# A change to a kernel

A Trainium2 kernel in Tile. Each change is traced through the code before it is run; then its result is given, and at the end why.

## The inputs

From the reference program:

~~~python
D_MODEL = 1024
BATCH = 1
SEQ = 1024
DEPTH = 1
N_MEM = 256
MIX_WIDTH = D_MODEL
POOL_WIDTH = MIX_WIDTH // 2
POOL_GROUPS = 4
POOL_GROUP_DIM = POOL_WIDTH // POOL_GROUPS
POOL_WINDOWS = (2, 4, 8, 16)
GLA_VALUE_WIDTH = MIX_WIDTH - POOL_WIDTH
GLA_KEY_WIDTH = GLA_VALUE_WIDTH // 2
GLA_HEADS = 4
GLA_DK = GLA_KEY_WIDTH // GLA_HEADS
GLA_DV = GLA_VALUE_WIDTH // GLA_HEADS
GLA_GATE_RANK = 16
GLA_GATE_NORMALIZER = 16.0
GLA_CHUNK = 64
OFF_Q = POOL_WIDTH
OFF_K = OFF_Q + GLA_KEY_WIDTH
OFF_V = OFF_K + GLA_KEY_WIDTH
OFF_G = OFF_V + GLA_VALUE_WIDTH
OFF_R = OFF_G + GLA_GATE_RANK
IN_PROJ_WIDTH = OFF_R + GLA_VALUE_WIDTH
XATTN_HEADS = 4
XATTN_HEAD_DIM = D_MODEL // XATTN_HEADS
D_FF = 2816
CONV_WIDTH = 3
EPS = 1e-6
kernel_name = 'hybrid_pool_gla_memxattn_convffn'
_drawn_inputs = setup_inputs
def setup_inputs(seed: int = 0) -> dict:
    key = jax.random.key(seed)
    ks = jax.random.split(key, 24)
    f32 = jnp.float32
    L = DEPTH
    def nrm(k, shape, scale):
        return jax.random.normal(k, shape, f32) * scale
    def gain(k, shape):
        return 1.0 + 0.05 * jax.random.normal(k, shape, f32)
    return {
        'x': jax.random.normal(ks[0], (BATCH, SEQ, D_MODEL), f32),
        'mem': jax.random.normal(ks[1], (BATCH, N_MEM, D_MODEL), f32),
        'norm_mix_w': gain(ks[2], (L, D_MODEL)),
        'w_in': nrm(ks[3], (L, D_MODEL, IN_PROJ_WIDTH), D_MODEL ** -0.5),
        'pool_w': nrm(ks[4], (L, POOL_GROUPS, POOL_GROUP_DIM, POOL_GROUP_DIM), POOL_GROUP_DIM ** -0.5),
        'pool_scale': 0.5 + 0.05 * jax.random.normal(ks[5], (L, POOL_WIDTH), f32),
        'gk_w2': nrm(ks[6], (L, GLA_GATE_RANK, GLA_KEY_WIDTH), GLA_GATE_RANK ** -0.5),
        'gk_b': nrm(ks[7], (L, GLA_KEY_WIDTH), 0.1),
        'gla_norm_w': gain(ks[8], (L, GLA_DV)),
        'w_out': nrm(ks[9], (L, MIX_WIDTH, D_MODEL), MIX_WIDTH ** -0.5),
        'norm_xattn_w': gain(ks[10], (L, D_MODEL)),
        'norm_mem_w': gain(ks[11], (L, D_MODEL)),
        'xattn_wq': nrm(ks[12], (L, D_MODEL, D_MODEL), D_MODEL ** -0.5),
        'xattn_wkv': nrm(ks[13], (L, D_MODEL, 2 * D_MODEL), D_MODEL ** -0.5),
        'xattn_wo': nrm(ks[14], (L, D_MODEL, D_MODEL), D_MODEL ** -0.5),
        'norm_ffn_w': gain(ks[15], (L, D_MODEL)),
        'ffn_w_up': nrm(ks[16], (L, D_MODEL, 2 * D_FF), D_MODEL ** -0.5),
        'ffn_conv_w': nrm(ks[17], (L, CONV_WIDTH, 2 * D_FF), CONV_WIDTH ** -0.5),
        'ffn_conv_b': nrm(ks[18], (L, 2 * D_FF), 0.01),
        'ffn_w_down': nrm(ks[19], (L, D_FF, D_MODEL), D_FF ** -0.5),
        'norm_final_w': gain(ks[20], (D_MODEL,)),
    }
def setup_inputs(seed=0):
    import zlib
    import numpy as np
    out = dict(_drawn_inputs(seed))
    spreads = {}
    factors = {'gk_b': 3.033,
     'norm_xattn_w': 8.0,
     'norm_mem_w': 7.453,
     'ffn_conv_b': 48.639,
     'norm_ffn_w': 8.0}
    for name, (base, spread) in spreads.items():
        noise = np.random.default_rng([zlib.crc32(name.encode()), seed]).standard_normal(out[name].shape)
        drawn = base * np.exp(spread * noise) if base else spread * noise
        out[name] = __import__('jax').numpy.asarray(drawn.astype(out[name].dtype))
    for name, factor in factors.items():
        out[name] = (out[name] * factor).astype(out[name].dtype)
    return out
~~~

## The kernel

This version passes the check below.

~~~python
from contextlib import ExitStack
import concourse.bass as bass
import concourse.tile as tile
from concourse import mybir
from concourse.masks import make_identity
from concourse._compat import with_exitstack
F32 = mybir.dt.float32
F32R = mybir.dt.float32r
AF = mybir.ActivationFunctionType
ALU = mybir.AluOpType
AX = mybir.AxisListType
PSUM = bass.MemoryType.PSUM
P = 128
T = 1024
D = 1024
KT = D // P
TB = 512
NB = T // TB
M = 256
DFF = 2816
NF = DFF // P
EPS = 1e-6
WINDOWS = (2, 4, 8, 16)
HALO = 16
OFF_Q, OFF_K, OFF_V, OFF_R = 512, 768, 1024, 1552
class Pair:
    def __init__(self, hi, lo):
        self.hi, self.lo = hi, lo
    def __getitem__(self, idx):
        return Pair(self.hi[idx], self.lo[idx])
@with_exitstack
def hybrid_layer(ctx: ExitStack, tc: tile.TileContext, x, mem, norm_mix_w, w_in, pool_w, pool_scale,
                 gk_w2, gk_b, gla_norm_w, w_out, norm_xattn_w, norm_mem_w, wq, wkv, wo,
                 norm_ffn_w, w_up, conv_w, conv_b, w_down, norm_final_w, out):
    nc = tc.nc
    const = ctx.enter_context(tc.tile_pool(name="const", bufs=1))
    big = ctx.enter_context(tc.tile_pool(name="big", bufs=40))
    wts = ctx.enter_context(tc.tile_pool(name="wts", bufs=4))
    tmp = ctx.enter_context(tc.tile_pool(name="tmp", bufs=6))
    small = ctx.enter_context(tc.tile_pool(name="small", bufs=8))
    first = ExitStack()
    mixc = first.enter_context(tc.tile_pool(name="mixc", bufs=1))
    psA = first.enter_context(tc.tile_pool(name="psA", bufs=5, space=PSUM))
    psB = first.enter_context(tc.tile_pool(name="psB", bufs=3, space=PSUM))
    uid = [0]
    def nm(s):
        uid[0] += 1
        return f"{s}{uid[0]}"
    def f4(*shape):
        return big.tile([P, *shape], F32, tag="big", name=nm("f"))
    def r4(*shape):
        return big.tile([P, *shape], F32R, tag="big", name=nm("r"))
    def t2(n=528):
        return tmp.tile([P, n], F32, tag="tmp", name=nm("t"))
    def sc(n):
        return small.tile([P, n], F32, tag="small", name=nm("s"))
    def bankA():
        return psA.tile([P, 512], F32, tag="psA", name=nm("pa"))
    def bankB():
        return psB.tile([P, 512], F32, tag="psB", name=nm("pb"))
    def mm3(ps, l, r, start, stop):
        nc.tensor.matmul(ps, l.hi, r.hi, start=start, stop=False)
        nc.tensor.matmul(ps, l.hi, r.lo, start=False, stop=False)
        nc.tensor.matmul(ps, l.lo, r.hi, start=False, stop=stop)
    def split(dst, src, scale=None):
        if scale is None:
            nc.scalar.activation(dst.hi, src, AF.Copy)
            nc.vector.tensor_tensor(dst.lo, src, dst.hi.bitcast(F32), ALU.subtract)
        else:
            nc.scalar.activation(dst.hi, src, AF.Copy, scale=scale)
            nc.vector.scalar_tensor_tensor(dst.lo, src, scale, dst.hi.bitcast(F32), ALU.mult, ALU.subtract)
    def cols(src, c0):
        return chunk((src[:, c0:c0 + P].rearrange("(k p) c -> p k c", p=P), KT, P))
    def rows(src, k0, nk, c0, n):
        return chunk((src[k0 * P:(k0 + nk) * P, c0:c0 + n].rearrange("(k p) c -> p k c", p=P), nk, n))
    def wunit(src, a, b):
        w = Pair(wts.tile([P, a, b], F32R, tag="whi", name=nm("wh")),
                 wts.tile([P, a, b], F32R, tag="wlo", name=nm("wl")))
        ia = nc.scalar.activation(w.hi, src, AF.Copy)
        ib = nc.vector.tensor_tensor(w.lo, src, w.hi.bitcast(F32), ALU.subtract)
        if starting:
            tc.keep_in_program_order(ia)
            tc.keep_in_program_order(ib)
        return w
    def chunk(spec):
        src, a, b = spec
        raw = []
        def unit(half):
            if half == 0:
                raw.append(wts.tile([P, a, b], F32, tag="wraw", bufs=2, name=nm("wr")))
                dma(raw[0], src)
            return wunit(raw[0][:, half * (a // 2):(half + 1) * (a // 2), :], a // 2, b)
        return [lambda: unit(0), lambda: unit(1)]
    class Stream:
        AHEAD = 2
        def __init__(self):
            self.make, self.units, self.pos = [], [], 0
        def load(self, upto):
            while len(self.units) < min(upto, len(self.make)):
                self.units.append(self.make[len(self.units)]())
        def take(self, ahead=AHEAD):
            self.load(self.pos + 1 + ahead)
            w, self.units[self.pos] = self.units[self.pos], None
            self.pos += 1
            return w
    ws = Stream()
    starting = [True]
    class Job:
        def __init__(self, specs, gen):
            self.specs, self.gen, self.done, self.open = specs, gen, False, False
    plan = []
    def job(specs, gen):
        j = Job(specs, gen)
        for c in specs:
            ws.make.extend(c)
        plan.append(j)
        return j
    def step():
        if not plan or not plan[0].open:
            return None
        j = plan[0]
        if not hasattr(j.gen, "__next__"):
            j.gen = j.gen()
        for cost in j.gen:
            return cost
        j.done = True
        plan.pop(0)
        return 0.0
    def fill(us):
        while us > 0:
            c = step()
            if c is None:
                return
            us -= c
    def finish(j):
        while not j.done:
            plan[0].open = True
            step()
    def weave(chain):
        for us in chain:
            fill(us)
    def proj_feat(ps, h, n=TB):
        for k in range(KT):
            if k % 4 == 0:
                w = ws.take()
            mm3(ps, w[:, k % 4, :], h.k(k), k == 0, k == KT - 1)
            yield n * 3 / 2400
    def proj_tok(banks, feat, nk, step_k, n):
        for kc in range(0, nk, step_k // 2):
            w = ws.take()
            for i, ps in enumerate(banks):
                for kk in range(step_k // 2):
                    a = feat.k(kc + kk)
                    mm3(ps, a[:, i * P:(i + 1) * P], w[:, kk, :], kc + kk == 0, kc + kk == nk - 1)
                    yield n * 3 / 2400
    class Feat:
        def __init__(self, n, nk=KT):
            self.per = 1024 // n
            self.hi = [r4(self.per, n) for _ in range(nk // self.per)]
            self.lo = [r4(self.per, n) for _ in range(nk // self.per)]
        def k(self, k):
            return Pair(self.hi[k // self.per][:, k % self.per, :], self.lo[k // self.per][:, k % self.per, :])
        def put(self, k0, nk, c0, n, src, scale=None):
            for j in range(0, nk, self.per):
                m = min(self.per, nk)
                t, o = (k0 + j) // self.per, (k0 + j) % self.per
                split(Pair(self.hi[t][:, o:o + m, c0:c0 + n], self.lo[t][:, o:o + m, c0:c0 + n]),
                      src[:, j:j + m, :], scale)
    class Parts:
        def __init__(self):
            self.parts = []
        def k(self, k):
            return self.parts[k // 2].k(k % 2)
    ident = const.tile([P, P], F32, name="ident")
    make_identity(nc, ident)
    halfneg = const.tile([P, 4], F32, name="halfneg")
    nc.gpsimd.memset(halfneg, -0.5)
    def dma(dst, src):
        ins = nc.sync.dma_start(out=dst, in_=src)
        if starting:
            tc.keep_in_program_order(ins)
    def bcast_row(src, q=nc.gpsimd):
        w = f4(D)
        ins = q.dma_start(out=w, in_=src.partition_broadcast(P))
        if starting:
            tc.keep_in_program_order(ins)
        return w
    def load_x(t):
        xt = f4(D)
        dma(xt, x[t * P:(t + 1) * P, :])
        return xt
    def normed(xt, wb):
        y = f4(D)
        ss = sc(1)
        nc.scalar.activation(y, xt, AF.Square, accum_out=ss)
        nc.gpsimd.tensor_scalar(ss, ss, 1.0 / D, EPS, ALU.mult, ALU.add)
        rs = sc(1)
        nc.gpsimd.tensor_tensor(rs, ss, halfneg[:, 0:1], ALU.pow)
        nc.vector.scalar_tensor_tensor(y, xt, rs, wb, ALU.mult, ALU.mult)
        return y
    def put_T(xn, feat, c0):
        for q in range(2):
            ps = bankB()
            for j in range(4):
                nc.tensor.transpose(ps[:, j * P:(j + 1) * P], xn[:, (4 * q + j) * P:(4 * q + j + 1) * P], ident)
            feat.put(4 * q, 4, c0, P, ps.rearrange("p (k c) -> p k c", k=4))
    def norm_feat(tiles, wb, feat):
        ahead = normed(tiles[0](), wb)
        yield 3.0
        for i in range(len(tiles)):
            xn = ahead
            if i + 1 < len(tiles):
                ahead = normed(tiles[i + 1](), wb)
            put_T(xn, feat, i * P)
            yield 2.5
    hmix = [None, None]
    vv, gl, kf, qf, rr, mixs = ([None, None] for _ in range(6))
    def vg_job(b):
        def gen():
            v = vv[b] = [f4(2, 512), f4(2, 512)]
            g = gl[b] = t2(64).rearrange("p (t c) -> p t c", t=4)
            for half in range(2):
                banks = [bankA() for _ in range(4)]
                yield from proj_tok([ps[:, 0:264] for ps in banks], hmix[b], KT, 4, 264)
                for i, ps in enumerate(banks):
                    vt = v[i // 2][:, i % 2, :]
                    if half == 0:
                        nc.scalar.activation(vt[:, 0:264], ps[:, 0:264], AF.Copy)
                    else:
                        nc.vector.tensor_copy(g[:, i, :], ps[:, 248:264])
                        nc.scalar.activation(vt[:, 264:512], ps[:, 0:248], AF.Copy)
        return job([rows(w_in, kc, 4, OFF_V + half * 264, 264) for half in range(2) for kc in (0, 4)], gen)
    def feat_job(src, c0, nf, h, evac, n=TB):
        def gen():
            for f in range(nf):
                ps = bankA()
                yield from proj_feat(ps[:, 0:n], h(), n)
                evac(f, ps[:, 0:n])
        return job([cols(src, c0 + f * P) for f in range(nf)], gen)
    def kq_job(b, off, dst):
        def evac(f, ps):
            if f == 0:
                dst[b] = f4(2, TB)
            nc.scalar.activation(dst[b][:, f, :], ps, AF.Copy)
        return feat_job(w_in, off, 2, lambda: hmix[b], evac)
    def r_job(b):
        def evac(f, ps):
            if f == 0:
                rr[b] = [f4(2, TB), f4(2, TB)]
            nc.scalar.activation(rr[b][f // 2][:, f % 2, :], ps, AF.Copy)
        return feat_job(w_in, OFF_R, 4, lambda: hmix[b], evac)
    def pool_mm(b, g, pooled):
        ps = bankB()
        nc.tensor.matmul(ps, poolw[:, g, :], pooled[:, 0:TB], start=True, stop=True)
        split(mixs[b].k(g), ps, pscale(g))
    def pool_job(b):
        def gen():
            pend = None
            for g, w in enumerate(WINDOWS):
                ps = bankA()
                yield from proj_feat(ps, hmix[b])
                pt = t2()
                nc.vector.tensor_copy(pt[:, 0:HALO], phalo[:, g, :])
                nc.scalar.activation(pt[:, HALO:], ps, AF.Copy)
                if b + 1 < NB:
                    nc.vector.tensor_copy(phalo[:, g, :], pt[:, TB:])
                s, o = pt, 0
                for j in range(g + 1):
                    d = 1 << j
                    o += d
                    s2 = t2()
                    nc.vector.tensor_tensor(s2[:, o:], s[:, o:], s[:, o - d:TB + HALO - d], ALU.add)
                    s = s2
                pooled = s2 = t2()
                nc.vector.scalar_tensor_tensor(pooled[:, 0:TB], s[:, HALO:], 1.0 / w, pt[:, HALO:], ALU.mult,
                                               ALU.subtract)
                if b == 0:
                    nc.vector.tensor_tensor(pooled[:, 0:w], s[:, HALO:HALO + w], invcnt[:, 0:w], ALU.mult)
                    nc.vector.tensor_tensor(pooled[:, 0:w], pooled[:, 0:w], pt[:, HALO:HALO + w], ALU.subtract)
                if pend:
                    pool_mm(*pend)
                    yield 0.9
                pend = (b, g, pooled)
            yield from spare(5.0)
            pool_mm(*pend)
        return job([cols(w_in, g * P) for g in range(4)], gen)
    def spare(us):
        return
        yield
    xres = [None] * 8
    def tok_job(src, feat, b, c0, n, reload=False):
        sk = 1024 // n
        def gen():
            banks = [bankA() for _ in range(4)]
            yield from proj_tok([ps[:, 0:n] for ps in banks], feat(), KT, sk, n)
            if reload:
                for i in range(4):
                    xres[4 * b + i] = load_x(4 * b + i)
            for i in range(4):
                xr = xres[4 * b + i][:, c0:c0 + n]
                nc.vector.tensor_tensor(xr, banks[i][:, 0:n], xr, ALU.add)
        return job([rows(src, kc, sk, c0, n) for kc in range(0, KT, sk)], gen)
    mem_t = Pair(None, None)
    att = {}
    def kmem_evac(f, ps):
        if f == 0:
            att["K"] = Feat(M)
        att["K"].put(f, 1, 0, M, ps.unsqueeze(1))
    def vmem_gen():
        V = att["V"] = [Pair(r4(D), r4(D)) for _ in range(2)]
        for half in range(2):
            banks = [bankA() for _ in range(2)]
            yield from proj_tok(banks, att["m"], KT, 2, 512)
            for i in range(2):
                split(V[i][:, half * 512:(half + 1) * 512], banks[i])
    hx, oo = [None, None], [None, None]
    def q_job(b, hd):
        def evac(f, ps):
            if f == 0:
                att["q", b, hd] = Feat(TB, 2)
            att["q", b, hd].put(f, 1, 0, TB, ps.unsqueeze(1), 0.0625)
        return feat_job(wq, hd * 256, 2, lambda: hx[b], evac)
    J = {}
    J["km"] = feat_job(wkv, 0, 8, lambda: att["m"], kmem_evac, M)
    J["vm"] = job([rows(wkv, kc, 2, D + half * 512, 512) for half in range(2) for kc in range(0, KT, 2)], vmem_gen)
    for b in range(NB):
        J["vg", b] = vg_job(b)
        J["k", b] = kq_job(b, OFF_K, kf)
        J["q", b] = kq_job(b, OFF_Q, qf)
        J["r", b] = r_job(b)
        J["p", b] = pool_job(b)
        for c0 in (0, 512):
            J["wout", b, c0] = tok_job(w_out, lambda b=b: mixs[b], b, c0, 512, c0 == 0)
    for hd in range(4):
        J["xq", 0, hd] = q_job(0, hd)
    for hd in range(4):
        J["xq", 1, hd] = q_job(1, hd)
        J["wo", 0, hd] = tok_job(wo, lambda: oo[0], 0, hd * 256, 256)
    for c0 in (0, 512):
        J["wo", 1, c0] = tok_job(wo, lambda: oo[1], 1, c0, 512)
    def allow(*keys):
        for k in keys:
            J[k].open = True
    def load_m(i):
        mt = f4(D)
        dma(mt, mem[i * P:(i + 1) * P, :])
        return mt
    mts = [load_m(0)]
    wb_mem = bcast_row(norm_mem_w, nc.sync)
    mts.append(load_m(1))
    att["m"] = Feat(M)
    xn = [normed(mts[i], wb_mem) for i in range(2)]
    ws.load(2)
    put_T(xn[0], att["m"], 0)
    put_T(xn[1], att["m"], P)
    xts = [load_x(i) for i in range(2)]
    wb_mix = bcast_row(norm_mix_w, nc.sync)
    xts += [load_x(i) for i in range(2, 4)]
    hmix[0] = Feat(TB)
    rows_a = f4(P)
    rows_b = f4(P)
    nc.gpsimd.dma_start(out=rows_a[0:88, :], in_=conv_w[0:2, :].rearrange("w (f p) -> (w f) p", p=P))
    nc.gpsimd.dma_start(out=rows_b[0:44, :], in_=conv_w[2, :].rearrange("(f p) -> f p", p=P))
    nc.gpsimd.dma_start(out=rows_b[44:88, :], in_=conv_b.rearrange("(f p) -> f p", p=P))
    nc.gpsimd.dma_start(out=rows_b[88:92, :], in_=pool_scale.rearrange("(f p) -> f p", p=P))
    nc.gpsimd.dma_start(out=rows_b[92:93, :], in_=gla_norm_w.rearrange("(f p) -> f p", p=P))
    gkw = mixc.tile([17, 256], F32, name="gkw")
    nc.gpsimd.dma_start(out=gkw[0:16, :], in_=gk_w2)
    nc.gpsimd.dma_start(out=gkw[16:17, :], in_=gk_b.rearrange("(o c) -> o c", o=1))
    poolw = mixc.tile([P, 4, P], F32, name="poolw")
    nc.gpsimd.dma_start(out=poolw, in_=pool_w.rearrange("g c d -> c g d"))
    tm = mixc.tile([P, 130], F32, name="tm")
    nc.gpsimd.memset(tm, 0.0)
    nc.gpsimd.memset(tm[0:64, 0:64], -0.0625)
    nc.gpsimd.memset(tm[64:128, 64:128], 0.0625)
    nc.gpsimd.memset(tm[0:64, 128:129], 0.0625)
    nc.gpsimd.memset(tm[64:128, 129:130], 0.0625)
    nc.gpsimd.affine_select(out=tm[0:64, 0:64], in_=tm[0:64, 0:64], pattern=[[-1, 64]], compare_op=ALU.is_gt,
                            fill=0.0, base=0, channel_multiplier=1)
    nc.gpsimd.affine_select(out=tm[64:128, 64:128], in_=tm[64:128, 64:128], pattern=[[1, 64]],
                            compare_op=ALU.is_ge, fill=0.0, base=0, channel_multiplier=-1)
    invcnt = mixc.tile([P, 16], F32, name="invcnt")
    for t in range(16):
        nc.gpsimd.memset(invcnt[:, t:t + 1], 1.0 / (t + 1))
    glT = mixc.tile([17, TB], F32, name="glT")
    nc.gpsimd.memset(glT, 1.0)
    qbd = mixc.tile([P, 2, 2, P], F32, name="qbd")
    nc.gpsimd.memset(qbd, 0.0)
    state = mixc.tile([P, 2, P], F32, name="state")
    phalo = mixc.tile([P, 4, HALO], F32, name="phalo")
    nc.gpsimd.memset(phalo, 0.0)
    vec = const.tile([P, 181], F32, name="vec")
    def make_vec():
        ps = bankB()
        nc.tensor.transpose(ps[:, 0:88], rows_a[0:88, :], ident[0:88, 0:88])
        nc.tensor.transpose(ps[:, 88:181], rows_b[0:93, :], ident[0:93, 0:93])
        nc.vector.tensor_copy(vec, ps[:, 0:181])
    def cw(j, f):
        return vec[:, j * 44 + f:j * 44 + f + 1]
    def cb(f):
        return vec[:, 132 + f:133 + f]
    def pscale(g):
        return vec[:, 176 + g:177 + g]
    gnw = vec[:, 180:181]
    def gla(b):
        lg = f4(4, 256)
        ps = bankB()
        for i in range(4):
            nc.tensor.transpose(ps[0:16, i * P:(i + 1) * P], gl[b][:, i, :], ident)
        nc.vector.tensor_copy(glT[0:16, :], ps[0:16, :])
        yield 1.0
        zs = []
        for j in range(2):
            ps = bankB()
            for i in range(2):
                c = 2 * j + i
                nc.tensor.matmul(ps[:, i * 256:(i + 1) * 256], glT[:, c * P:(c + 1) * P], gkw, start=True, stop=True)
            a = t2(512)
            nc.scalar.activation(a, ps, AF.Abs)
            zs.append((ps, a))
        for ps, a in zs:
            nc.scalar.activation(a, a, AF.Exp, scale=-1.0)
        for ps, a in zs:
            nc.scalar.activation(a, a, AF.Ln, bias=1.0)
        for j, (ps, a) in enumerate(zs):
            nc.vector.scalar_tensor_tensor(lg[:, 2 * j:2 * j + 2, :].rearrange("p t c -> p (t c)"), ps, 0.0, a,
                                           ALU.min, ALU.subtract)
        yield 5.0
        v, k, q = vv[b], kf[b], qf[b]
        pend = None
        for c in range(4):
            first = b == 0 and c == 0
            cs = slice(c * P, (c + 1) * P)
            vc = v[c // 2][:, c % 2, :]
            ps = bankB()
            gm = ps[:, 0:260].rearrange("p (h i) -> p h i", h=2)
            for hp in range(2):
                nc.tensor.matmul(gm[:, hp, :], lg[:, c, hp * P:(hp + 1) * P], tm, start=True, stop=True)
            e1 = t2(260).rearrange("p (h i) -> p h i", h=2)
            nc.scalar.activation(e1, gm, AF.Exp)
            kk = t2(512)
            ks = kk[:, 0:256].rearrange("p (h i) -> p h i", h=2)
            kt = kk[:, 256:512]
            nc.scalar.activation(ks, gm[:, :, 0:P], AF.Exp, scale=-1.0)
            qs = qbd
            for hh in range(2):
                ps_ = slice(64 * hh, 64 * hh + 64)
                nc.vector.scalar_tensor_tensor(qs[ps_, :, hh, :], q[ps_, :, cs], 0.125, e1[ps_, :, 0:P],
                                               ALU.mult, ALU.mult)
            nc.vector.tensor_tensor(ks, ks, k[:, :, cs], ALU.mult)
            if not first:
                for hp in range(2):
                    nc.vector.tensor_scalar(state[:, hp, :], state[:, hp, :], e1[:, hp, P:P + 1], None, ALU.mult)
            if pend:
                pend()
            yield 3.0
            ps = bankB()
            for hp in range(2):
                nc.tensor.matmul(ps[:, hp * 256:(hp + 1) * 256], ks[:, hp, :],
                                 qs[:, hp, :, :].rearrange("p h i -> p (h i)"), start=True, stop=True)
            st = t2(512)
            nc.scalar.activation(st, ps, AF.Copy)
            st3 = st.rearrange("p (h i) -> p h i", h=4)
            nc.gpsimd.affine_select(out=st3, in_=st3, pattern=[[0, 4], [1, P]], compare_op=ALU.is_ge, fill=0.0,
                                    base=0, channel_multiplier=-1)
            ps = bankB()
            for hp in range(2):
                nc.tensor.transpose(ps[:, hp * P:(hp + 1) * P], ks[:, hp, :], ident)
            nc.scalar.activation(kt, ps[:, 0:256], AF.Copy)
            yield 2.5
            po = bankB()
            for h in range(4):
                hp, hh = h // 2, h % 2
                o = po[:, h * P:(h + 1) * P]
                nc.tensor.matmul(o, st3[:, h, :], vc[:, h * P:(h + 1) * P], start=True, stop=first)
                if not first:
                    nc.tensor.matmul(o, qs[:, hp, hh, :], state[:, hp, :], start=False, stop=True)
            if not (b == NB - 1 and c == 3):
                ps = bankB()
                kv = ps.rearrange("p (h e) -> p h e", h=2)
                for hp in range(2):
                    nc.tensor.matmul(kv[:, hp, :], kt[:, hp * P:(hp + 1) * P], vc[:, hp * 256:(hp + 1) * 256],
                                     start=True, stop=True)
                for hh in range(2):
                    ps_ = slice(64 * hh, 64 * hh + 64)
                    kvd = kv[ps_, :, hh * P:(hh + 1) * P]
                    if first:
                        nc.vector.tensor_copy(state[ps_, :, :], kvd)
                    else:
                        nc.vector.tensor_tensor(state[ps_, :, :], kvd, state[ps_, :, :], ALU.add)
                for hp in range(2):
                    nc.vector.tensor_scalar(state[:, hp, :], state[:, hp, :], e1[:, hp, P + 1:P + 2], None, ALU.mult)
            on = t2(512)
            on3 = on.rearrange("p (h e) -> p h e", h=4)
            po3 = po.rearrange("p (h e) -> p h e", h=4)
            nc.scalar.activation(on, po, AF.Square)
            ss = sc(4)
            nc.vector.tensor_reduce(ss, on3, AX.X, ALU.add)
            nc.gpsimd.tensor_scalar(ss, ss, 1.0 / P, EPS, ALU.mult, ALU.add)
            rs = sc(4)
            nc.gpsimd.tensor_tensor(rs, ss, halfneg, ALU.pow)
            nc.vector.tensor_tensor(on3, po3, rs.unsqueeze(2).broadcast_to([P, 4, P]), ALU.mult)
            def close(on3=on3, c=c, cs=cs):
                finish(J["r", b])
                if c == 0:
                    for t in rr[b]:
                        nc.scalar.activation(t, t, AF.Silu)
                ps = bankB()
                for h in range(4):
                    nc.tensor.transpose(ps[:, h * P:(h + 1) * P], on3[:, h, :], ident)
                ps3 = ps.rearrange("p (h e) -> p h e", h=4)
                m = t2(512).rearrange("p (h e) -> p h e", h=4)
                for j in range(2):
                    nc.vector.scalar_tensor_tensor(m[:, 2 * j:2 * j + 2, :], ps3[:, 2 * j:2 * j + 2, :], gnw,
                                                   rr[b][j][:, :, cs], ALU.mult, ALU.mult)
                mixs[b].put(4, 4, c * P, P, m)
            pend = close
            yield 2.0
        yield 2.0
        pend()
    starting.clear()
    allow("km", "vm")
    weave(norm_feat([lambda i=i: xts[i] for i in range(4)], wb_mix, hmix[0]))
    make_vec()
    finish(J["vm"])
    mixs[0] = Feat(TB)
    finish(J["q", 0])
    allow(("r", 0), ("p", 0))
    weave(gla(0))
    finish(J["p", 0])
    allow(("wout", 0, 0), ("wout", 0, 512))
    hmix[1] = Feat(TB)
    weave(norm_feat([lambda i=i: load_x(4 + i) for i in range(4)], wb_mix, hmix[1]))
    finish(J["q", 1])
    mixs[1] = Feat(TB)
    allow(("r", 1), ("p", 1))
    wb_x = bcast_row(norm_xattn_w)
    weave(gla(1))
    finish(J["p", 1])
    allow(("wout", 1, 0), ("wout", 1, 512))
    hx[0] = Feat(TB)
    weave(norm_feat([lambda i=i: xres[i] for i in range(4)], wb_x, hx[0]))
    def attend(b, hd):
        q, K, V = att["q", b, hd], att["K"], att["V"]
        if hd == 0:
            oo[b] = Parts()
        pT = Feat(TB, 2)
        prs = []
        for i in range(2):
            ps = bankB()
            for t in range(2):
                ts_ = slice((2 * i + t) * P, (2 * i + t + 1) * P)
                for kk in range(2):
                    mm3(ps[:, t * M:(t + 1) * M], q.k(kk)[:, ts_], K.k(2 * hd + kk), kk == 0, kk == 1)
            ps3 = ps.rearrange("p (t m) -> p t m", t=2)
            mx = sc(2)
            nc.vector.tensor_reduce(mx, ps3, AX.X, ALU.max, negate=True)
            pr = t2(512)
            sm = sc(2)
            for t in range(2):
                nc.scalar.activation(pr[:, t * M:(t + 1) * M], ps3[:, t, :], AF.Exp,
                                     bias=mx[:, t:t + 1], accum_out=sm[:, t:t + 1])
            rc = sc(2)
            nc.vector.reciprocal(rc, sm)
            for t in range(2):
                nc.vector.tensor_scalar(pr[:, t * M:(t + 1) * M], pr[:, t * M:(t + 1) * M],
                                        rc[:, t:t + 1], None, ALU.mult)
            prs.append(pr)
            yield 1.0 + i
        for i in range(2):
            ps = bankB()
            for mc in range(2):
                for t in range(2):
                    nc.tensor.transpose(ps[:, (2 * mc + t) * P:(2 * mc + t + 1) * P],
                                        prs[i][:, t * M + mc * P:t * M + (mc + 1) * P], ident)
            pT.put(0, 2, 2 * i * P, 2 * P, ps.rearrange("p (j t) -> p j t", j=2))
            yield 1.0 + i
        o = Feat(TB, 2)
        oo[b].parts.append(o)
        for e in range(2):
            f = 2 * hd + e
            ps = bankA()
            for mc in range(2):
                mm3(ps, V[mc][:, f * P:(f + 1) * P], pT.k(mc), mc == 0, mc == 1)
            o.put(e, 1, 0, TB, ps.unsqueeze(1))
    finish(J["wout", 1, 512])
    allow(("xq", 0, 0))
    hx[1] = Feat(TB)
    weave(norm_feat([lambda i=i: xres[4 + i] for i in range(4)], wb_x, hx[1]))
    finish(J["xq", 0, 0])
    for hd in range(4):
        nxt = ("xq", 0, hd + 1) if hd < 3 else ("xq", 1, 0)
        allow(nxt)
        weave(attend(0, hd))
        finish(J[nxt])
    for hd in range(4):
        finish(J["xq", 1, hd])
        allow(("wo", 0, hd))
        weave(attend(1, hd))
    finish(J["wo", 0, 3])
    allow(("wo", 1, 0), ("wo", 1, 512))
    wb_f = bcast_row(norm_ffn_w)
    H3 = [Feat(TB)]
    weave(norm_feat([lambda i=i: xres[i] for i in range(4)], wb_f, H3[0]))
    finish(J["wo", 1, 512])
    first.close()
    psU = ctx.enter_context(tc.tile_pool(name="psU", bufs=6, space=PSUM))
    psB = ctx.enter_context(tc.tile_pool(name="psD", bufs=2, space=PSUM))
    wsum = ctx.enter_context(tc.tile_pool(name="wsum", bufs=2))
    def bankU():
        return psU.tile([P, 512], F32, tag="psU", name=nm("pu"))
    def s2():
        return wsum.tile([P, 512], F32, tag="wsum", name=nm("ws"))
    def asf(r):
        return r.bitcast(F32)
    FP = 2
    NPLAIN = 2
    HK = KT // 2
    gs = {}
    raws = [0]
    def conv(ps, f, halo, keep):
        if keep:
            h = sc(2)
            nc.vector.tensor_copy(h, ps[:, TB - 2:TB])
        c = t2(512)
        nc.scalar.activation(c, ps, AF.Identity, bias=cb(f), scale=cw(2, f))
        nc.vector.scalar_tensor_tensor(c[:, 1:], ps[:, 0:TB - 1], cw(1, f), c[:, 1:], ALU.mult, ALU.add)
        nc.vector.scalar_tensor_tensor(c[:, 2:], ps[:, 0:TB - 2], cw(0, f), c[:, 2:], ALU.mult, ALU.add)
        if halo is not None:
            nc.vector.scalar_tensor_tensor(c[:, 0:1], halo[:, 1:2], cw(1, f), c[:, 0:1], ALU.mult, ALU.add)
            nc.vector.scalar_tensor_tensor(c[:, 0:2], halo, cw(0, f), c[:, 0:2], ALU.mult, ALU.add)
        return (c, h) if keep else (c, None)
    def swiglu(f, b, cg, cv):
        nc.scalar.activation(cg, cg, AF.Silu)
        nc.vector.tensor_tensor(cg, cg, cv, ALU.mult)
        g = r4(2, TB)
        gs[f, b] = Pair(g[:, 0, :], g[:, 1, :])
        split(gs[f, b], cg)
    def up_plain(f):
        def gen():
            u, halo, c = {}, {}, {}
            order = [(i, b) for i in range(2) for b in range(NB)]
            if f == 0:
                order = [(i, b) for b in range(NB) for i in range(2)]
            for i, b in order:
                if b == 0:
                    u[i] = [ws.take(0), ws.take(0 if f == 0 else ws.AHEAD)]
                ps = bankU()
                for k in range(KT):
                    mm3(ps, u[i][k // HK][:, k % HK, :], H3[b].k(k), k == 0, k == KT - 1)
                    yield 0.65
                c[i, b], halo[i] = conv(ps, i * NF + f, halo.get(i), b == 0)
                if (1 - i, b) in c:
                    swiglu(f, b, c[0, b], c[1, b])
        return job([cols(w_up, (off + f) * P) for off in (0, NF)], gen)
    def strassen_units(f):
        st = {}
        def raw(i):
            raws[0] += 1
            pool, tag, bufs = (wsum, "wraw3", 1) if raws[0] % 3 == 0 else (wts, "wraw", 2)
            t = pool.tile([P, KT, P], F32, tag=tag, bufs=bufs, name=nm("wr"))
            c0 = (i * NF + f) * P
            dma(t, w_up[:, c0:c0 + P].rearrange("(k p) c -> p k c", p=P))
            return t[:, 0:HK, :], t[:, HK:KT, :]
        def v4():
            return s2().rearrange("p (k c) -> p k c", k=HK)
        def a11():
            st[11], st[12] = raw(0)
            return wunit(st[11], HK, P)
        def n2():
            st[21], st[22] = raw(1)
            st[1], st[2] = v4(), v4()
            nc.gpsimd.tensor_tensor(st[1], st[21], st[22], ALU.add)
            nc.gpsimd.tensor_tensor(st[2], st[1], st[11], ALU.subtract)
            return wunit(st[2], HK, P)
        def n3():
            st[3] = v4()
            nc.gpsimd.tensor_tensor(st[3], st[11], st[21], ALU.subtract)
            return wunit(st[3], HK, P)
        def n4():
            nc.gpsimd.tensor_tensor(st[2], st[12], st[2], ALU.subtract)
            return wunit(st[2], HK, P)
        return [a11, n2, lambda: wunit(st[12], HK, P), lambda: wunit(st[1], HK, P), n3, n4,
                lambda: wunit(st[22], HK, P)]
    def up_strassen(f):
        fg, fv = f, NF + f
        def gen():
            def product(B):
                w, ps = ws.take(), bankU()
                for k in range(HK):
                    mm3(ps, w[:, k, :], B(k), k == 0, k == HK - 1)
                    yield 0.65
                return ps
            def add(dst, ps, other):
                nc.vector.tensor_tensor(dst, ps, other, ALU.add)
            ps = yield from product(lambda k: H3[0].k(k))
            g0, u, w, v1 = t2(512), t2(512), None, None
            nc.scalar.activation(g0, ps, AF.Copy)
            ps = yield from product(lambda k: TT[2].k(k))
            add(u, ps, g0)
            ps = yield from product(lambda k: H3[0].k(HK + k))
            add(g0, ps, g0)
            cg0, hg = conv(g0, fg, None, True)
            ps = yield from product(lambda k: TT[1].k(k))
            g1 = t2(512)
            add(g1, ps, u)
            ps = yield from product(lambda k: H3[1].k(k))
            v1 = t2(512)
            add(v1, ps, g1)
            add(u, ps, u)
            ps = yield from product(lambda k: H3[1].k(HK + k))
            add(g1, ps, g1)
            cg1, _ = conv(g1, fg, hg, False)
            ps = yield from product(lambda k: TT[4].k(k))
            add(u, ps, u)
            cv0, hv = conv(u, fv, None, True)
            swiglu(f, 0, cg0, cv0)
            cv1, _ = conv(v1, fv, hv, False)
            swiglu(f, 1, cg1, cv1)
        return job([strassen_units(f)], gen)
    def down_mm(ps, part, t, u):
        for i in range(FP):
            g = gs[part * FP + i, t // 4]
            mm3(ps, g[:, (t % 4) * P:(t % 4 + 1) * P], u[i][:, 0, :], i == 0, i == FP - 1)
            yield 0.65
    def down_job(part):
        last = part == NF // FP - 1
        def gen():
            if last:
                wb = bcast_row(norm_final_w)
                u = [ws.take(0) for _ in range(4)]
                for t in range(8):
                    for half in range(2):
                        ps = bankB() if (2 * t + half) % 3 else bankU()
                        yield from down_mm(ps, part, t, u[2 * half:])
                        xr = xres[t][:, half * 512:(half + 1) * 512]
                        nc.vector.tensor_tensor(xr, ps, xr, ALU.add)
                    nc.sync.dma_start(out=out[t * P:(t + 1) * P, :], in_=normed(xres[t], wb))
                return
            for half in range(2):
                u = [ws.take(0), ws.take()]
                for t in range(8):
                    ps = bankB()
                    yield from down_mm(ps, part, t, u)
                    xr = xres[t][:, half * 512:(half + 1) * 512]
                    nc.vector.tensor_tensor(xr, ps, xr, ALU.add)
        return job([rows(w_down, part * FP, FP, half * 512, 512) for half in range(2)], gen)
    def up_job(f):
        return up_plain(f) if f < NPLAIN else up_strassen(f)
    ups, downs = [up_job(0), up_job(1)], []
    for part in range(NF // FP):
        if 2 * part + 2 < NF:
            ups.append(up_job(2 * part + 2))
        downs.append(down_job(part))
        if 2 * part + 3 < NF:
            ups.append(up_job(2 * part + 3))
    TT = {i: None for i in (1, 2, 4)}
    def whole(feat, k):
        h = feat.k(k)
        r = t2(512)
        nc.gpsimd.tensor_tensor(r, asf(h.hi), asf(h.lo), ALU.add)
        return r
    def put1(feat, k, src):
        feat.put(k, 1, 0, TB, src.unsqueeze(1))
    def sums():
        for i in TT:
            TT[i] = Feat(TB, HK)
        for k in range(HK):
            b11, b12 = whole(H3[0], k), whole(H3[1], k)
            nc.vector.tensor_tensor(b11, b12, b11, ALU.subtract)
            put1(TT[1], k, b11)
            b22 = whole(H3[1], HK + k)
            nc.vector.tensor_tensor(b22, b22, b11, ALU.subtract)
            put1(TT[2], k, b22)
            b21 = whole(H3[0], HK + k)
            nc.vector.tensor_tensor(b21, b21, b22, ALU.subtract)
            put1(TT[4], k, b21)
            yield 5.0
    def sums3():
        for k in range(HK):
            b12, b22 = whole(H3[1], k), whole(H3[1], HK + k)
            nc.vector.tensor_tensor(b22, b22, b12, ALU.subtract)
            put1(H3[1], k, b22)
    ws.load(ws.pos + 2)
    H3.append(Feat(TB))
    ups[0].open = True
    n3 = norm_feat([lambda i=i: xres[4 + i] for i in range(4)], wb_f, H3[1])
    for us in n3:
        fill(min(us, 2.0))
    ups[1].open = True
    weave(sums())
    finish(ups[1])
    sums3()
    for j in list(plan):
        finish(j)
_INS = ["x", "mem", "norm_mix_w", "w_in", "pool_w", "pool_scale", "gk_w2", "gk_b", "gla_norm_w", "w_out",
        "norm_xattn_w", "norm_mem_w", "xattn_wq", "xattn_wkv", "xattn_wo", "norm_ffn_w", "ffn_w_up",
        "ffn_conv_w", "ffn_conv_b", "ffn_w_down", "norm_final_w"]
def kernel(**inputs):
    import numpy as _np
    import concourse.bacc as _bacc
    from concourse.bass_utils import run_bass_kernel_spmd as _run
    nc = _bacc.Bacc("TRN2", target_bir_lowering=False, num_devices=1)
    arrays, args = {}, []
    for name in _INS:
        a = _np.ascontiguousarray(inputs[name])
        if name != "norm_final_w":
            a = a.reshape(a.shape[1:])
        arrays[f"in_{name}_dram"] = a
        args.append(nc.dram_tensor(f"in_{name}_dram", a.shape, mybir.dt.from_np(a.dtype), kind="ExternalInput").ap())
    args.append(nc.dram_tensor("out_0_dram", (T, D), F32, kind="ExternalOutput").ap())
    with tile.TileContext(nc) as tc:
        hybrid_layer(tc, *args)
    r = _run(nc, [arrays], core_ids=[0])
    return r.results[0]["out_0_dram"].reshape(1, T, D)
~~~

## The check

Each version is built for the chip and then run in the instruction-level simulator with its race detector on. The run must end, and the outputs must be finite and agree with the reference within bounds. A version can fail by a data race, a semaphore race, a deadlock, NaN or inf, wrong values, a read of memory that it has not written, or a refusal by the build. The simulator fills memory that was never written with NaN and refuses most reads of bytes that still belong to an earlier tile. Tile gives a tile its slot at its first write; tiles of one tag take their slots in the order in which the code first writes them, while other ready work may be reordered; a deadlock over slots is found when the kernel is built.

## Change 1, to the kernel above

~~~diff
--- before.py
+++ after.py
@@ -43,6 +43,7 @@
     psA = first.enter_context(tc.tile_pool(name="psA", bufs=5, space=PSUM))
     psB = first.enter_context(tc.tile_pool(name="psB", bufs=3, space=PSUM))
     uid = [0]
+    psum_open = [True]
     def nm(s):
         uid[0] += 1
         return f"{s}{uid[0]}"
@@ -57,6 +58,8 @@
     def bankA():
         return psA.tile([P, 512], F32, tag="psA", name=nm("pa"))
     def bankB():
+        if not psum_open:
+            return bankU()
         return psB.tile([P, 512], F32, tag="psB", name=nm("pb"))
     def mm3(ps, l, r, start, stop):
         nc.tensor.matmul(ps, l.hi, r.hi, start=start, stop=False)
@@ -604,11 +607,10 @@
     weave(norm_feat([lambda i=i: xres[i] for i in range(4)], wb_f, H3[0]))
     finish(J["wo", 1, 512])
     first.close()
-    psU = ctx.enter_context(tc.tile_pool(name="psU", bufs=6, space=PSUM))
-    psB = ctx.enter_context(tc.tile_pool(name="psD", bufs=2, space=PSUM))
+    psU = ctx.enter_context(tc.tile_pool(name="psU", bufs=8, space=PSUM))
+    psum_open.clear()
+    bankU = lambda: psU.tile([P, 512], F32, tag="psU", name=nm("pu"))
     wsum = ctx.enter_context(tc.tile_pool(name="wsum", bufs=2))
-    def bankU():
-        return psU.tile([P, 512], F32, tag="psU", name=nm("pu"))
     def s2():
         return wsum.tile([P, 512], F32, tag="wsum", name=nm("ws"))
     def asf(r):
@@ -617,7 +619,7 @@
     NPLAIN = 2
     HK = KT // 2
     gs = {}
-    raws = [0]
+    raws = [1]
     def conv(ps, f, halo, keep):
         if keep:
             h = sc(2)
@@ -682,7 +684,7 @@
             return wunit(st[2], HK, P)
         return [a11, n2, lambda: wunit(st[12], HK, P), lambda: wunit(st[1], HK, P), n3, n4,
                 lambda: wunit(st[22], HK, P)]
-    def up_strassen(f):
+    def up_strassen(f, between=None):
         fg, fv = f, NF + f
         def gen():
             def product(B):
@@ -701,6 +703,8 @@
             ps = yield from product(lambda k: H3[0].k(HK + k))
             add(g0, ps, g0)
             cg0, hg = conv(g0, fg, None, True)
+            if between:
+                yield from between[1]()
             ps = yield from product(lambda k: TT[1].k(k))
             g1 = t2(512)
             add(g1, ps, u)
@@ -717,13 +721,16 @@
             swiglu(f, 0, cg0, cv0)
             cv1, _ = conv(v1, fv, hv, False)
             swiglu(f, 1, cg1, cv1)
-        return job([strassen_units(f)], gen)
+        units = strassen_units(f)
+        if between:
+            return job([units[:3], *between[0], units[3:]], gen)
+        return job([units], gen)
     def down_mm(ps, part, t, u):
         for i in range(FP):
             g = gs[part * FP + i, t // 4]
             mm3(ps, g[:, (t % 4) * P:(t % 4 + 1) * P], u[i][:, 0, :], i == 0, i == FP - 1)
             yield 0.65
-    def down_job(part):
+    def down(part):
         last = part == NF // FP - 1
         def gen():
             if last:
@@ -731,7 +738,7 @@
                 u = [ws.take(0) for _ in range(4)]
                 for t in range(8):
                     for half in range(2):
-                        ps = bankB() if (2 * t + half) % 3 else bankU()
+                        ps = bankU()
                         yield from down_mm(ps, part, t, u[2 * half:])
                         xr = xres[t][:, half * 512:(half + 1) * 512]
                         nc.vector.tensor_tensor(xr, ps, xr, ALU.add)
@@ -740,20 +747,20 @@
             for half in range(2):
                 u = [ws.take(0), ws.take()]
                 for t in range(8):
-                    ps = bankB()
+                    ps = bankU()
                     yield from down_mm(ps, part, t, u)
                     xr = xres[t][:, half * 512:(half + 1) * 512]
                     nc.vector.tensor_tensor(xr, ps, xr, ALU.add)
-        return job([rows(w_down, part * FP, FP, half * 512, 512) for half in range(2)], gen)
-    def up_job(f):
-        return up_plain(f) if f < NPLAIN else up_strassen(f)
-    ups, downs = [up_job(0), up_job(1)], []
-    for part in range(NF // FP):
+        return [rows(w_down, part * FP, FP, half * 512, 512) for half in range(2)], gen
+    plain = [up_plain(f) for f in range(NPLAIN)]
+    up_strassen(2, down(0))
+    up_strassen(3)
+    for part in range(1, NF // FP):
         if 2 * part + 2 < NF:
-            ups.append(up_job(2 * part + 2))
-        downs.append(down_job(part))
+            up_strassen(2 * part + 2)
+        job(*down(part))
         if 2 * part + 3 < NF:
-            ups.append(up_job(2 * part + 3))
+            up_strassen(2 * part + 3)
     TT = {i: None for i in (1, 2, 4)}
     def whole(feat, k):
         h = feat.k(k)
@@ -783,13 +790,13 @@
             put1(H3[1], k, b22)
     ws.load(ws.pos + 2)
     H3.append(Feat(TB))
-    ups[0].open = True
+    plain[0].open = True
     n3 = norm_feat([lambda i=i: xres[4 + i] for i in range(4)], wb_f, H3[1])
     for us in n3:
         fill(min(us, 2.0))
-    ups[1].open = True
+    plain[1].open = True
     weave(sums())
-    finish(ups[1])
+    finish(plain[1])
     sums3()
     for j in list(plan):
         finish(j)
~~~

### Trace

1. The diff, hunk by hunk.
- `psum_open = [True]` is a new Python flag.
- Once the flag is cleared, `bankB()` returns `bankU()` with tag `psU`.
- Pools `psU` (6) and `psD` (2) become one `psU` with 8 bufs, and `bankU` becomes a lambda.
- `raws` starts at 1, which shifts which raw loads take `wraw3` (1 slot) or `wraw` (2 slots).
- `up_strassen` gains `between`, which runs a down generator after the third product and splices its units into the stream.
- `down` returns `(specs, gen)` and uses only `bankU`.
- The job order is rebuilt, and `ups` becomes `plain`.

2. PSUM. `first.close()` frees `psA` (5) and `psB` (3) before `psU` takes 8 banks of [128, 512] fp32, which is 8 × 2 KiB = 16 KiB per partition, the same as 6 + 2 before. After the close `bankB` is called only by `put_T` in `n3`, and by then `bankU` is bound in the enclosing scope. The closed `psB` is not touched again because of the early return. Each bank is evacuated right after its matmuls, so eight shared slots cannot run out.

3. Stream order against `take` order. For f=2, `ws.make` receives a11, n2, w12, then two `rows` chunks (D0, D1, D2, D3), then w1, n3, n4, w22. The generator takes three products, then the four takes of `down(0)`, then four products, so the two orders match. The job order afterwards is up3, up4, down1, up5, up6, down2 and so on to down10, as in the old code. `down(0)` reads `gs[0..1, b]`, which `finish(plain[1])` has completed.

4. Raw slot assignment. `raw` increments first and then tests `% 3 == 0`. With the start at 1, the counts are as follows.
- f=2: raw(0) has count 2 and takes `wraw`; raw(1) has count 3 and takes `wraw3`.
- f=3: counts 4 and 5, both `wraw`.
- f=4: count 6 takes `wraw3`, count 7 takes `wraw`.
- f=5: count 8 takes `wraw`, count 9 takes `wraw3`.

The `chunk` loads of the down weights also use `wraw`.

5. How long does R0(2), the raw(0) tile of f=2, live? It is read by a11, by n2 (`st[11]`), by w12, by n3 (`st[11] - st[21]`) and by n4 (`st[12] - st[2]`). It therefore holds one `wraw` slot until n4. R1(2) sits in `wraw3` until w22. That leaves one `wraw` slot for the two down chunks DA (units D0, D1) and DB (units D2, D3).

6. Program order of the loads, with `AHEAD = 2` and units numbered U0=a11, U1=n2, U2=w12, U3..U6=D0..D3, U7=w1, U8=n3, U9=n4, U10=w22.
- Take U0 loads through U2.
- Take U1 makes U3, which issues the DA DMA.
- Take U2 makes U4.
- Half 0: `take(0)` at pos 3 loads nothing new; `take()` at pos 4 loads up to index 6, making U5 (the DB DMA) and U6.
- Half 1: `take(0)` at pos 5 loads nothing; `take()` at pos 6 makes U7 and U8.
- Product 4 makes U9, product 5 makes U10, and product 6 makes a11 of f=3.

7. Does DB wait on something that waits on DB? DB needs the slot of DA, which is released once U3 and U4 are split. Those need `whi`/`wlo` slots (4 each): U3 takes the slot after the last plain unit, and U4 takes the slot of U0, free after product 1. Neither depends on DB, so this closes.

8. Unit slots through the down section.
- U5 and U6 need two more slots while U3 and U4 are live through half 0. They take the slots of U1 and U2, whose products come before the down matmuls.
- U7 and U8 take the slots of U3 and U4, free after half 0, whose matmuls precede them in program order.
- U9 takes the slot of U5, free after half 1.

At most four units are live at once.

9. `wsum` has 2 slots for `s2()`. n2 writes `st[1]` and `st[2]`. n3 needs a third tile, `st[3]`, which waits for `st[1]` to be released by w1 (U7). U7 is made before U8 and needs only the slot of U3. `st[2]` is released after U9. No cycle forms here.

10. Later raw loads.
- f=3: R0(3) takes the slot left by DB (released after U6). R1(3) takes the slot of R0(2), released by U9, which precedes it.
- f=4: R0(4) goes to the free `wraw3`. R1(4) waits for R0(3), released at n4 of f=3.
- down1: DA needs the slot of R1(3), released at w22 of f=3; DB follows DA or the end of R1(4).
- f=5: R0(5) follows DA of down1, and R1(5) takes `wraw3` after n4 of f=4.

The pattern repeats with period 3 in f. Outside f=2, every earlier raw has all its readers made before the next job's first unit, and a job needs at most two raws. The last case, f=21, has counts 40 and 41 in `wraw`, and down10 then follows readers that were already made. Its four `take(0)` units fill exactly four slots.

11. `tmp` has 6 slots. At the `between` point the live tiles are `u` and `cg0`, since `g0` is finished after `conv`. The down generator allocates no `t2`, so the peak of the product chain is unchanged. `hg` in `small` stays live longer, but down0 calls no `sc`.

12. `big` has 40 slots. `gs[0..1]` (4 tiles) are now released in the middle of up2, before its `swiglu` allocates `gs[2]`; before the change they were released after it. The peak falls there. At down1 the tiles `gs[2]`, `gs[3]` and `gs[4]` are live, 6 in all, the same count as in the old order.

13. Data hazards from running down0 earlier. Down0 adds into `xres[t]`, and `n3` reads `xres[4..7]` for `H3[1]`. The `for us in n3` loop ends before `plain[1].open`, so those reads precede the adds in program order and Tile orders them. Could `fill` enter up2 early, before `sums3`? `step` returns None when `not plan[0].open`, and up2 is opened only by `finish` in the final loop. `finish(plain[1])` stops at `j.done`. The units U0 and U1, prefetched during `plain[1]`, touch weights only. The argument `down(0)` is evaluated without calling `job`, so no duplicate job enters `plan`, and parts 0..10 each run once. The order of the additions into `xres` is unchanged.

14. SBUF space. No tag or buf count changes, and `wraw3` is still used.

15. Weighing. No read lacks an earlier writer, and no instruction or operand type is new. The riskiest point is the slot chain in which R0(2) holds a `wraw` slot across down0 while DA and DB share the other. It is closed by `raws = [1]`, which sends R1(2) to `wraw3`; with the old start, count 1 and count 2 would fill both `wraw` slots and DA would wait on n4. The version should pass.

Verdict before the run: it passes the check (chance of passing: 88 in 100).

### Result

The version passed the check.

## Why change 1 passed

A near version deadlocked:

~~~text
DeadlockException: Deadlock detected!
Tile wr1332_6899 (needed by I-6900, InstDMACopy from kernel.py::182) is waiting for a slot of tag 'wraw3' of pool 'wsum' (bufs=1); all of that tag's slots are held by wr1289_6697.
Tile wr1246_6465 (needed by I-6466, InstDMACopy from kernel.py::182) is waiting for a slot of tag 'wraw' of pool 'wts' (bufs=2); all of that tag's slots are held by wr1218_6329, wr1221_6335.
Tile ws1270_6587 (needed by I-6588, InstTensorTensor from kernel.py::680) is waiting for a slot of tag 'wsum' of pool 'wsum' (bufs=2); all of that tag's slots are held by ws1222_6337, ws1223_6338.
[cut]
~~~

From that version to this one:

~~~diff
--- before.py
+++ after.py
@@ -620,5 +620,5 @@
     HK = KT // 2
     gs = {}
-    raws = [0]
+    raws = [1]
     def conv(ps, f, halo, keep):
         if keep:
~~~

The weakest place is the raw weight tiles of `up_strassen(2, down(0))`. The tile from `raw(0)` is read as late as `n4`, in `st[12] - st[2]`, and that unit now comes after the four down units. The two `rows(w_down, ...)` chunks also need `wraw` slots (`bufs=2`). The rule comes from the code and the checker: a slot frees only after its tile's last reader, so a load deadlocks if all of its tag's slots are held by tiles whose readers depend on it.

With `raws = [1]`, f=2 draws counts 2 and 3. `raws[0] % 3 == 0` sends `raw(1)` to `wraw3`, and the down chunks share the free `wraw` slot in turn.

With `raws = [0]`, the counts are 1 and 2, so both raws hold `wraw` until `n4` and `wunit(st[22], HK, P)`. Down0 needs four `whi`/`wlo` units ahead of those, and its first load has no slot. The message shows wr1246_6465 waiting on `wraw`, held by wr1218_6329 and wr1221_6335, which by the `nm` numbering are the first down chunk and the two f=2 raws (`a11` names wr1218 and its unit pair, then `n2` names wr1221, ws1222 and ws1223). By the same numbering the `wsum` wait is `n3`'s `st[3]`, and the `wraw3` wait is f=4's count 6 behind f=3's count 3; both lie behind the blocked down chunk. The original kernel also has `raws = [0]`, but there down jobs came after all seven units. That deadlock yields no program, so nothing reaches a chip. The pass settles nothing about the chip.

The trace in hindsight. Steps 4 to 8 decided it: count 3 sends R1(2) to `wraw3`, leaving one `wraw` slot for DA and DB. Step 15 named the old start as the deadlock, which the near run confirms.

Step 10 is wrong in "The pattern repeats with period 3 in f": only the tag choice has period 3, while a down job follows every second f, so the joint pattern has period 6. Cases such as f=6 (counts 10 and 11, both `wraw`) followed by down2 are closed by the step's next sentence, that every earlier raw has its readers made before the next job's first unit. Step 7's "U3 takes the slot after the last plain unit" holds: U3 reuses that last plain unit's slot once its matmuls end. The pass settles the slot-chain doubt.

To carry over. When one job's weight loads are spliced into the middle of another's stream, list which tiles of the shared tag still have readers after the splice and check that a slot remains for the spliced loads. Recount any rotating counter that picks the tag, starting from its initial value.
